# A change to a kernel

A Trainium2 kernel in raw Bass. Each change is traced through the code before it is run; then its result is given, and at the end why.

## The inputs

From the reference program:

~~~python
D_MODEL = 1024
BATCH = 1
SEQ = 256
DEPTH = 4
CHUNK = 64
N_MIXERS = 3
EPS = 1e-6
DSA_HEADS = 16
DSA_HEAD_DIM = D_MODEL // DSA_HEADS
IDX_HEADS = 8
IDX_DIM = 64
TOPK_MAX = 256
Q_BLOCK = CHUNK
DSA_IN = 3 * D_MODEL + IDX_HEADS * IDX_DIM + IDX_DIM + IDX_HEADS
NEG_INF = -1e30
RWKV_HEAD = 64
RWKV_HEADS = D_MODEL // RWKV_HEAD
LORA_DECAY = 64
LORA_A = 64
LORA_GATE = 128
GN_EPS = 64e-5
S5_GROUP = 16
S5_GROUPS = D_MODEL // S5_GROUP
S5_STATE = 64
DT_MIN = 1e-3
DT_MAX = 1e-1
D_FF = 2816
CONV_W = 3
N_A = (DEPTH + 2) // 3
N_B = (DEPTH + 1) // 3
N_C = DEPTH // 3
kernel_name = 'hybrid_dsa_rwkv7_s5_convffn'
~~~

The reference program's inputs, by name, type and shape:

~~~text
x: float32 [1, 256, 1024]
norm_mix: float32 [4, 1024]
norm_ffn: float32 [4, 1024]
dsa_w_in: float32 [2, 1024, 3656]
dsa_q_norm: float32 [2, 64]
dsa_k_norm: float32 [2, 64]
dsa_kidx_norm: float32 [2, 64]
dsa_w_out: float32 [2, 1024, 1024]
rwkv_mu: float32 [1, 6, 1024]
rwkv_w_rkv: float32 [1, 3, 1024, 1024]
rwkv_w0: float32 [1, 1024]
rwkv_w1: float32 [1, 1024, 64]
rwkv_w2: float32 [1, 64, 1024]
rwkv_a0: float32 [1, 1024]
rwkv_a1: float32 [1, 1024, 64]
rwkv_a2: float32 [1, 64, 1024]
rwkv_g1: float32 [1, 1024, 128]
rwkv_g2: float32 [1, 128, 1024]
rwkv_k_k: float32 [1, 1024]
rwkv_k_a: float32 [1, 1024]
rwkv_r_k: float32 [1, 16, 64]
rwkv_ln_g: float32 [1, 1024]
rwkv_ln_b: float32 [1, 1024]
rwkv_w_out: float32 [1, 1024, 1024]
s5_a_re: float32 [1, 64, 64]
s5_a_im: float32 [1, 64, 64]
s5_log_step: float32 [1, 64]
s5_b_re: float32 [1, 64, 64, 16]
s5_b_im: float32 [1, 64, 64, 16]
s5_c_re: float32 [1, 64, 16, 64]
s5_c_im: float32 [1, 64, 16, 64]
s5_d: float32 [1, 1024]
s5_w_glu: float32 [1, 1024, 2048]
s5_b_glu: float32 [1, 2048]
ffn_w_up: float32 [4, 1024, 5632]
ffn_conv_w: float32 [4, 3, 5632]
ffn_conv_b: float32 [4, 5632]
ffn_w_down: float32 [4, 2816, 1024]
~~~

## The kernel

This version passes the check below. Parts that the changes do not touch are left out, as marked.

~~~python
from contextlib import ExitStack
import numpy as np
import concourse.bass as bass
from concourse import mybir
ALU = mybir.AluOpType
ACT = mybir.ActivationFunctionType
AX_X = mybir.AxisListType.X
F32 = mybir.dt.float32
F32R = mybir.dt.float32r
P = 128
D = 1024
T = 256
DEPTH = 4
DC = D // P
TT = T // P
# ... lines 16 to 19 left out
IDX_HEADS = 8
# ... lines 21 to 23 left out
FC = F // P
MASKED = -1e30
TAKEN = -3e38
TILE = 256
# ... lines 28 to 38 left out
S5_L = 8
S5_N = T // S5_L
S5_G = 64
S5_C = 16
S5_H = S5_G // 2
S5_Q = S5_H // 4
TWO_PI = 6.283185307179586
PAR = {}
# ... lines 47 to 55 left out
    PAR[_name] = (_n, _rows)
    _n += _rows
PAR_ROWS = _n
PAR_BLOCKS = -(-PAR_ROWS // P)
# ... lines 60 to 66 left out
class Marks:
    def __init__(self, sem):
        self.sem, self.n = sem, 0
    def mark(self, ins):
        ins.then_inc(self.sem, 1)
        self.n = self.n + 1
        return self.n
class Plan:
# ... lines 75 to 80 left out
        self.half = {}
# ... lines 82 to 95 left out
    def fill(self, key, bank):
        self.fills[bank] += 1
        self.bank[key] = (bank, self.fills[bank])
# ... lines 99 to 107 left out
    for L in layers:
# ... lines 109 to 138 left out
def trunk(nc, A, out, layers=(0, 1, 2, 3)):
    plan = make_plan(layers)
    ctx = ExitStack()
    with ctx:
        sems = {}
        def sem(*name):
            if name not in sems:
                sems[name] = ctx.enter_context(nc.semaphore("_".join(str(x) for x in name)))
            return sems[name]
        def sb(name, *shape):
            return ctx.enter_context(nc.sbuf_tensor(name, [P, *shape], F32))
        xT = sb("xT", DC, T)
        ring = sb("ring", NSLOT, SLOT)
        par = sb("par", PAR_BLOCKS * P)
        ident = sb("ident", P)
        mean_all = sb("mean_all", P)
        mean_head = sb("mean_head", P)
        sum_head = sb("sum_head", P)
# ... lines 157 to 162 stand in the diff
        chunk_decay = sb("chunk_decay", DC, NCH)
        causal = sb("causal", P)
        half_pi = sb("half_pi", 1)
        eps = sb("eps", 3)
        area_at = -(-nc.sbuf_base // 64) * 64
        def placed(name, slot, shape, dtype=F32R):
            return nc.alloc_sbuf_tensor_at(name, [P, *shape], dtype, offset=area_at + int(slot * 2048) * 4)
        work = placed("work", 0, [20, 2048], F32)
# ... lines 171 to 178 left out
        psum = ctx.enter_context(nc.psum_tensor("psum", [P, 8, 512], F32))
        banks = [psum[:, i, :] for i in range(8)]
        def slot_view(s, a, b):
            return work[:, s, 0:a * b].rearrange("p (a b) -> p a b", a=a)
        def col(name, i=0, r=0):
            i += PAR[name][0]
            return par[:, i:i + 1] if isinstance(r, int) else par[:, bass.ds(r * ROUND + i, 1)]
# ... lines 186 to 206 left out
        hT = slot_view(16, DC, T)
        sq = [slot_view(8, DC, T), slot_view(13, DC, T)]
        def updates(L, ffn=0):
            return 4 * (1 + 2 * layers.index(L) + ffn)
        freed = {}
        for L in layers:
# ... lines 213 to 276 left out
        def round_weights(act, key, *blocks, r=0):
            n = plan.split[key]
            w = landed(act, key, r)
            for b in blocks or range(2):
                if n >= NSPLIT:
                    (wait_used if b else wait_half)(act, plan.split_tiles[n - NSPLIT], r)
                raw, high, _ = split_part(key, b, w)
                act.activation(high, raw, ACT.Copy).then_inc(sem("w_rounded", b), 1)
        def rest_of_weights(eng, key, b, r=0):
            n = plan.split[key]
            w = ring[:, plan.tile[key][1], :].rearrange("p (k n) -> p k n", n=TILE)
            raw, high, low = split_part(key, b, w)
# ... lines 289 to 313 left out
        def round_early(act, n, m):
# ... lines 315 to 317 left out
            for c in (2 * m, 2 * m + 1):
                act.activation(early_parts[n % 2][0][:, c, :], xT[:, c, :], ACT.Identity,
                               scale=gain_col(n, c)).then_inc(sem("early_rounded"), 1)
# ... lines 321 to 361 left out
        def norm_scale(dve, n, gain, L, then=lambda c: None):
# ... lines 363 to 381 left out
        def norm_index(L, ffn):
            return 2 * layers.index(L) + ffn
        def wait_h(eng, n, c=DC - 1):
            eng.wait_ge(sem("h_ready"), DC * n + c + 1)
        def wait_split_h(pe, n, c=DC - 1):
            pe.wait_ge(sem("h_split"), DC * h_splits(n) + c + 1)
        def project(pe, key, x, ready=None, halfway=None):
            wait_free(pe, key)
            parts = {}
            for k, b in chunks_and_blocks(DC, ready):
# ... lines 392 to 397 left out
                out_, start, stop = bank_of(key)[:, b * T:(b + 1) * T], k == 0 and (b == 0 or not ready), k == DC - 1
# ... lines 399 to 423 left out
        def add_residual(dve, L, s):
            for m in range(4):
# ... lines 426 to 429 left out
                dve.tensor_tensor(pair, pair, bank_of((L, s, m))[:, :].rearrange("p (a b) -> p a b", a=2),
                                  ALU.add).then_inc(sem("x_ready"), 1)
                dve.wait_ge(sem("x_ready"), updates(L) + m + 1)
                split_early(dve, norm_index(L, 1), m)
                add_squares(dve, norm_index(L, 1), m)
            ahead(rest_of_weights, dve, (L, s, 3), 0)
        def add_down(dve, L):
            for m in range(4):
# ... lines 438 to 444 stand in the diff
                pair = xT[:, 2 * m:2 * m + 2, :]
                sums = psum[:, DOWN_BANKS[m]:DOWN_BANKS[m] + 2, :]
                if m < 3:
                    vector_step.mark(dve.tensor_tensor(pair, pair, sums[:, :, T:2 * T], ALU.add))
                    dve.wait_ge(vector_step.sem, vector_step.n)
                dve.tensor_tensor(pair, pair, sums[:, :, 0:T], ALU.add).then_inc(sem("x_ready"), 1)
# ... lines 451 to 464 left out
        def send(sp, key, pieces, r=0):
            slot = plan.tile[key][1]
            wait_slot(sp, key, r)
            dst = ring[:, slot, :].rearrange("p (k n) -> p k n", n=TILE)
# ... lines 469 to 522 left out
        def before_s5(L):
            return L + 1 in layers and (L + 1) % 3 == 2
# ... lines 525 to 582 left out
        def mlp_act(act, L):
# ... lines 584 to 586 left out
            def pair(j, r):
                if j == 0:
                    ahead(round_weights, act, (L, "up", 1))
                for h in range(2):
# ... lines 591 to 596 left out
                    for b in range(2):
                        c = h * FC + 2 * j + b
                        act.activation(conv[:, j % 3, h, b, :], bank_of(key)[:, b * T:(b + 1) * T], ACT.Identity,
                                       bias=col("ffn_conv_b", c + L * 2 * FC, r),
                                       scale=col("ffn_conv_w", c + (L * 3 + 2) * 2 * FC, r)).then_inc(sem("tap2_done"), 1)
# ... lines 602 to 618 left out
        def at(c, r, n=2):
# ... lines 620 to 637 left out
        def scale_bank(dve, key, done, out_=None):
# ... lines 639 to 701 left out
        HG = 4
# ... lines 703 to 778 left out
            def turn(u):
                qt, g, nk = unit(u)
                pe.wait_ge(sem("prob_normed"), u + 1 + since("prob_normed", L))
                if u:
                    pe.wait_ge(sem("pt_copied"), before(u) + since("pt_copied", L))
                for i in range(HG * nk):
                    mm = pe.transpose(banks[4 + i // 4][:, (i % 4) * P:(i % 4 + 1) * P],
                                      prob[:, u % 2, i * P:(i + 1) * P], ident[:, :])
                mm.then_inc(sem("pt_full"), 1)
# ... lines 788 to 816 left out
                pe.wait_ge(sem("par_ready"), 3)
# ... lines 818 to 979 left out
        def dsa_dve(dve, L):
            j = L // 3
            step = vector_step
            def then(ins):
                dve.wait_ge(step.sem, step.mark(ins))
# ... lines 985 to 1083 left out
            for g in range(GROUPS):
# ... lines 1085 to 1087 left out
                dve.tensor_tensor(pair, banks[VALUE_BANK[g]][:, :], high.bitcast(F32), ALU.subtract).then_inc(sem("o_split"), 1)
# ... lines 1089 to 1100 left out
        big = flat[:, 0:4 * 2048].rearrange("p (h s t) -> p h s t", h=DC, s=4)
        PT_all = flat[:, 0:4 * 2048].rearrange("p (h z) -> p h z", h=DC)[:, :, 0:2 * NCH * HALF].rearrange(
# ... lines 1103 to 1109 stand in the diff
        hidden = work[:, 7, 0:512]
        csum, e_prev, e_in, e_neg = (slot_view(i, DC, T) for i in (17, 18, 19, 13))
        kk, kk_sq = slot_view(5, DC, T), slot_view(8, DC, T)
# ... lines 1113 to 1118 left out
        AT, KA, KR, BR, BN = range(5)
        MM = [group(p, 0, 2560).rearrange("p (w h s t) -> p w h s t", w=4, h=2, t=CH) for p in (0, 1)]
# ... lines 1121 to 1160 left out
        def strip(i):
            return slice(CH * i, CH * (i + 1))
        def tokens(w, i):
            t = w % 2 * P + i * CH
# ... lines 1165 to 1170 stand in the diff
            def lora_first():
                key = (L, "lora1", 0)
# ... lines 1173 to 1252 left out
            def products(s):
                def run(G):
                    if s == 1:
                        pe.wait_ge(sem("nat_done"), 4 * (G + 1))
                    for w in range(4):
                        for i in range(2):
                            hp, c = 2 * G + w // 2, tokens(w, i)
                            a_at, r_at = hp * 4 * T + c.start, 4 * 2048 + hp * T + c.start
                            for h in range(2):
                                r = half_rows(h)
                                both = flat[r, a_at:a_at + 2 * (r_at - a_at)].rearrange("p (x c) -> p x c", x=2)[:, :, 0:CH]
                                mm = pe.matmul(bank4(G)[2 * h + s - 1][strip(i), w * P:(w + 1) * P], big[r, hp, s, c], both,
                                               start=True, stop=True)
                    mm.then_inc(sem("products_full"), 1)
                return run
# ... lines 1268 to 1415 left out
                spread(q)
            for m in range(4):
# ... lines 1418 to 1423 stand in the diff
                act.activation(dst, bank_of((L, s, i))[:, :].rearrange("p (a b) -> p a b", a=2),
                               ACT.Copy).then_inc(sem("rkv_ready"), 1)
            def sigmoids(s, dst, b0):
                for i in range(4):
                    key = (L, s, i)
                    wait_full(act, key)
                    for b in range(2):
                        act.activation(dst[:, 2 * i + b, :], bank_of(key)[:, b * T:(b + 1) * T], ACT.Sigmoid,
                                       bias=col(b0, 2 * i + b)).then_inc(sem("wa_ready"), 1)
# ... lines 1433 to 1531 left out
        def rwkv_pool(pool, L):
# ... lines 1533 to 1548 left out
            for c in range(DC):
                pool.tensor_scalar(gT[:, c, :], gT[:, c, :], col("rwkv_ln_g", c), None, ALU.mult).then_inc(sem("gates_done"), 1)
# ... lines 1551 to 1556 left out
        def rwkv_dve(dve, L):
            step = vector_step
# ... lines 1559 to 1579 stand in the diff
            dve.wait_ge(sem("mixed"), 6 * DC)
            dve.wait_ge(sem("rkv_ready"), 4)
# ... lines 1582 to 1593 left out
            for c in range(DC):
                ins = dve.tensor_tensor_scan(csum[:, c, :], chunk_reset[:, :], sg[:, c, :], 0.0, ALU.mult, ALU.add)
                if c < DC - 1:
                    ins.then_inc(step.sem, 1)
                    step.n += 1
            ins.then_inc(sem("csum_done"), 1)
            dve.wait_ge(sem("csum_done"), 1)
            dve.tensor_tensor(e_prev[:, :, :], csum[:, :, :], sg[:, :, :], ALU.subtract).then_inc(sem("csum_done"), 1)
# ... lines 1602 to 1635 left out
            def mask_products(part):
                def run(G):
                    p = G % 2
                    dve.wait_ge(sem("products_full"), 6 * (G // 2) + 2 * part + G % 2 + 1)
                    for h in range(2):
                        bank = group_banks(G)[:, 2 * h + part % 2, :]
                        if part < 2:
                            dst = MM[p][:, :, h, AT:BR + 1:3, :] if part == 0 else MM[p][:, :, h, KA:KR + 1, :]
                            src, mask = bank.rearrange("p (w s t) -> p w s t", w=4, s=2), blocks[:, 0:2, :].unsqueeze(1)
                            mask = mask.to_broadcast([P, 4, 2, CH])
                        else:
                            dst, src = Tm[p][:, :, h], bank[:, 0:T].rearrange("p (x t n) -> p t x n", x=2, t=TT)
# ... lines 1648 to 1740 left out
        GW = S5_L * S5_C
        QG = S5_Q * GW
        FB, GC = (flat[:, i * 8192:(i + 1) * 8192].rearrange("p (q r g z) -> p q r g z", q=4, r=2, z=GW) for i in (0, 1))
        TZ = FB
        h_tok = work[:, 9, :].rearrange("p (h g s c) -> p h g s c", h=2, s=S5_L, c=S5_C)
        y_tok = work[:, 8, :].rearrange("p (h s g c) -> p h s g c", h=2, s=S5_L, c=S5_C)
        u_all = work[:, 10, :].rearrange("p (q h g n) -> p q h g n", q=4, h=2, n=S5_N)
        FT = work[:, 11, :].rearrange("p (i g r h q) -> p i g r h q", i=4, g=2, r=2, q=HALF)
        b_raw, c_raw = (work[:, 12, i * 1024:(i + 1) * 1024].rearrange("p (r g c) -> p r g c", r=2, c=S5_C) for i in (0, 1))
        V_all = work[:, 9, :].rearrange("p (q r z) -> p q r z", q=4, r=2)
        grid = [work[:, 13, i * 1024:(i + 1) * 1024].rearrange("p (g n) -> p g n", n=S5_N) for i in (0, 1)]
# ... lines 1752 to 1761 stand in the diff
        glu_gate = work[:, 4, :].rearrange("p (i t) -> p i t", t=T)
        glu_out = work[:, 5, 0:1024].rearrange("p (i t) -> p i t", t=T)
        def small(i, n=1):
            return work[:, 6, i * S5_H:(i + n) * S5_H]
        def table(i, n):
            return small(i, n).rearrange("p (k g) -> p k g", g=S5_H)
        A_RE, A_IM, STEP, SIGMA, TH, TURNS, ANGLE, CO_ARG, DEN, B_RE, B_IM, TMP = range(12)
# ... lines 1769 to 1775 stand in the diff
            for i in range(8):
                send_plain(sp, (L, "glu", i), A["s5_w_glu"][0], (i % 2) * D + (i // 2) * TILE)
        def s5_load(pool, L, part):
            if part == 0:
                pool.wait_ge(sem("x_ready"), updates(L) - 4)
            for gh in range(2):
                r, g = half_rows(gh), slice(gh * S5_H, (gh + 1) * S5_H)
                if part == 0:
                    pool.dma_start(work[r, 6, STEP * S5_H:(STEP + 1) * S5_H],
                                   A["s5_log_step"][0:1, g].to_broadcast([HALF, S5_H])).then_inc(sem("s5_in", 0), 16)
                for v, name in enumerate(("re", "im")):
                    if part == 0:
                        pool.dma_start(a_rows[:, v, r], A[f"s5_a_{name}"][0, g]).then_inc(sem("s5_in", 0), 16)
                    if part == 1:
                        pool.dma_start(c_rows[:, v, :, r],
                                       A[f"s5_c_{name}"][0, g].rearrange("(b g) c p -> (g c) b p", b=4)).then_inc(sem("s5_in", 1), 16)
# ... lines 1792 to 1797 stand in the diff
                rest_of_weights(pool, (L, "glu", i), 1)
            for i in range(8):
                ahead(rest_of_weights, pool, (L, "glu", i), 1)
        def s5_exponentials(act, part):
            if part == 0:
                for v in range(2):
                    act.wait_ge(sem("params_turned"), 1 + v + 1)
                    act.activation(c_raw[:, v].rearrange("p g c -> p (g c)"), banks[7 - v][:, :],
                                   ACT.Copy).then_inc(sem("c_ready"), 1)
                act.wait_ge(sem("s5_in", 0), 16 * S5_DMAS[0])
                act.activation(small(STEP), small(STEP), ACT.Exp).then_inc(sem("powers_ready"), 1)
            if part == 1:
                act.wait_ge(sem("angles_ready"), 1)
                for k in range(S5_L):
                    for first, s in ((MAG_N, -1.0), (MAG_P, 1.0)):
                        act.activation(small(first + k), small(SIGMA), ACT.Exp, scale=s * (k + 1)).then_inc(sem("powers_ready"), 1)
                act.wait_ge(sem("angles_ready"), 2)
                size = scalar_step.mark(act.activation(small(CO_ARG), small(ANGLE), ACT.Abs))
                act.activation(small(U_IM), small(ANGLE), ACT.Sin).then_inc(sem("powers_ready"), 1)
                act.wait_ge(scalar_step.sem, size)
                act.activation(small(U_RE), small(CO_ARG), ACT.Sin, bias=half_pi[:, 0:1],
                               scale=-1.0).then_inc(sem("powers_ready"), 1)
        def s5_act(act, L):
            act.wait_ge(sem("x_ready"), updates(L))
# ... lines 1822 to 1849 stand in the diff
                pair = y_s5[:, 2 * m:2 * m + 2, :]
                act.wait_ge(scalar_step.sem, scalar_step.mark(act.activation(pair, pair, ACT.Gelu_apprx_tanh)))
                act.activation(x_high[:, 2 * m:2 * m + 2, :], pair, ACT.Copy).then_inc(sem("gelu_rounded"), 1)
            for m in range(4):
                ahead(round_weights, act, (L, "glu", 2 * m))
                wait_full(act, (L, "glu", 2 * m + 1))
                for b in range(2):
                    c = 2 * m + b
                    act.activation(glu_gate[:, c, :], bank_of((L, "glu", 2 * m + 1))[:, b * T:(b + 1) * T], ACT.Sigmoid,
                                   bias=col("s5_b_glu", DC + c)).then_inc(sem("glu_gate"), 1)
# ... lines 1860 to 1875 left out
        def s5_pe(pe, L):
            n = norm_index(L, 0)
            for gh in range(2):
                wait_h(pe, n, 4 * gh + 3)
# ... lines 1880 to 1884 left out
                mm.then_inc(sem("h_full"), 1)
            for gh in range(2):
                pe.wait_ge(sem("htok_done"), 2 * gh + 2)
# ... lines 1888 to 1901 stand in the diff
                    for v in range(2):
                        at = (2 * e + v) * P
                        mm = pe.transpose(banks[FT_BANKS[i % len(FT_BANKS)]][:, at:at + P], FB[:, q, v, g0 + e], ident[:, :])
# ... lines 1905 to 1919 stand in the diff
                pe.wait_ge(sem("ft_done"), 4 * q + 4)
                if q:
                    pe.wait_ge(sem("v_turned"), q)
                for g in range(S5_Q):
                    for v in range(2):
                        for gh in range(2):
                            at = v * T + g * S5_N
                            mm = pe.matmul(banks[7][half_rows(gh), at:at + S5_N], FT[:, g // 2, g % 2, v, gh],
# ... lines 1928 to 1939 stand in the diff
                for half in range(2):
                    for g in range(half * 4, half * 4 + 4):
                        for v in range(2):
# ... lines 1943 to 1949 stand in the diff
            for q in range(4):
# ... lines 1951 to 1958 stand in the diff
                pe.wait_ge(sem("ytok_done"), 3 + gh)
# ... lines 1960 to 1966 stand in the diff
            for i in range(8):
                project(pe, (L, "glu", i), (x_high, x_low),
                        (lambda c: pe.wait_ge(sem("gelu_split"), c // 2 + 1)) if i == 0 else None)
        def s5_math(dve):
            step = vector_step
            def then(ins):
                dve.wait_ge(step.sem, step.mark(ins))
            def tt(out_, x, y, op):
                then(dve.tensor_tensor(out_, x, y, op))
            def ts(out_, x, a, b, op0, op1):
                then(dve.tensor_scalar(out_, x, a, b, op0, op1))
            def complex_product(re, im, a, b, t):
                tt(t, a[1], b[1], ALU.mult)
                tt(re, a[0], b[0], ALU.mult)
                tt(re, re, t, ALU.subtract)
                tt(t, a[1], b[0], ALU.mult)
# ... lines 1983 to 1995 stand in the diff
                    then(dve.scalar_tensor_tensor(out=small(L8_IM), in0=small(L8_RE), scalar=2.0, in1=small(L8_IM),
                                                  op0=ALU.mult, op1=ALU.mult))
                    tt(small(L8_RE), small(TURNS), small(TMP), ALU.subtract)
# ... lines 1999 to 2037 left out
            if part == 5:
# ... lines 2039 to 2045 stand in the diff
                x, y = (table(v, 1).to_broadcast([P, S5_L, S5_H]) for v in (x, y))
                tt(dst, table(U_RE, S5_L), x, ALU.mult)
                tt(table(GROW, S5_L), table(U_IM, S5_L), y, ALU.mult)
                tt(dst, dst, table(GROW, S5_L), (ALU.add, ALU.subtract)[part - 6])
                tt(dst, dst, table(MAG_N, S5_L), ALU.mult)
            if part == 8:
                then(dve.memset(grid[0][:, :, 0:1], 1.0))
                then(dve.memset(grid[1][:, :, 0:1], 0.0))
# ... lines 2054 to 2090 stand in the diff
            def turned_in(q):
# ... lines 2092 to 2132 stand in the diff
                rest_of_weights(dve, (L, "glu", i), 0)
            for c in range(DC):
                gh, q = divmod(c, 4)
                dve.wait_ge(sem("yt_full"), gh + 1)
# ... lines 2137 to 2143 stand in the diff
                dve.wait_ge(sem("gelu_rounded"), m + 1)
                dve.tensor_tensor(x_low[:, pair, :], y_s5[:, pair, :], x_high[:, pair, :].bitcast(F32),
                                  ALU.subtract).then_inc(sem("gelu_split"), 1)
            for m in range(4):
                ahead(rest_of_weights, dve, (L, "glu", 2 * m), 0)
                wait_full(dve, (L, "glu", 2 * m))
                dve.wait_ge(sem("glu_gate"), 2 * m + 2)
                for b in range(2):
                    c = 2 * m + b
                    ins = dve.scalar_tensor_tensor(out=glu_out[:, 2 * (m % 2) + b, :],
# ... lines 2154 to 2158 left out
                ins.then_inc(sem("glu_ready"), 1)
                dve.wait_ge(sem("glu_ready"), m + 1)
                pair = xT[:, 2 * m:2 * m + 2, :]
                dve.tensor_tensor(pair, pair, glu_out[:, 2 * (m % 2):2 * (m % 2) + 2, :],
                                  ALU.add).then_inc(sem("x_ready"), 1)
# ... lines 2164 to 2201 left out
            def then(ins):
                pool.wait_ge(step.sem, step.mark(ins))
# ... lines 2204 to 2223 left out
            def then(ins):
                pool.wait_ge(step.sem, step.mark(ins))
# ... lines 2226 to 2272 left out
        def copy_late_params(dve):
            dve.wait_ge(sem("par_full"), 2)
            for b in range(2):
# ... lines 2276 to 2281 stand in the diff
                dve.tensor_copy(xT[:, 2 * m:2 * m + 2, :].rearrange("p a b -> p (a b)"),
                                banks[m][:, :]).then_inc(sem("x_ready"), 1)
# ... lines 2284 to 2287 left out
            dve.tensor_copy(par[:, 0:EARLY_BLOCKS * P], banks[4][:, 0:EARLY_BLOCKS * P]).then_inc(sem("par_ready"), 1)
# ... lines 2289 to 2298 left out
        def store_act(act):
            for m in range(4):
                act.wait_ge(sem("x_turned"), 4 + m + 1)
                act.activation(out_tok[:, :, 2 * m * P:(2 * m + 2) * P],
                               banks[m][:, :].rearrange("p (b n) -> p b n", b=TT), ACT.Copy).then_inc(sem("out_ready"), 1)
# ... lines 2304 to 2312 left out
            act.wait_ge(sem("par_ready"), 1)
# ... lines 2314 to 2322 left out
            def then(c):
                if c == 3:
                    ahead(rest_of_weights, dve, (L, "i", 0), 0)
                if c == 5:
                    scale_bank(dve, (L, "i", 0), sem("qi_ready"), qiT[:, 0:2, :])
                if c == DC:
                    scale_bank(dve, (L, "i", 1), sem("qi_ready"), qiT[:, 2:4, :])
            return then
        def second_pair(dve, L):
            def then(c):
                if c == 3:
                    ahead(rest_of_weights, dve, (L, "up", 0), 0)
# ... lines 2335 to 2387 left out
        def _(dve):
            load_dve(dve)
            for L in layers:
                if layers.index(L) == 0:
                    start_dve(dve)
                if L % 3 == 0:
                    norm_scale(dve, norm_index(L, 0), "norm_mix", L, queries(dve, L))
# ... lines 2395 to 2400 stand in the diff
                [dsa_dve, rwkv_dve, s5_dve][L % 3](dve, L)
                norm_scale(dve, norm_index(L, 1), "norm_ffn", L, second_pair(dve, L))
# ... lines 2403 to 2418 left out
~~~

## The check

Each version is built for the chip and then run in the instruction-level simulator with its race detector on. The run must end, and the outputs must be finite and agree with the reference within bounds. A version can fail by a data race, a semaphore race, a deadlock, NaN or inf, wrong values, a read of memory that it has not written, or a refusal by the build. The simulator fills memory that was never written with NaN and refuses most reads of bytes that still belong to an earlier tile. The race detector takes semaphore waits and drains, with what follows from them, as order. Queue order serves between TensorE's matmuls and transposes, except in the row-tile case below; on another engine it does not order a compute instruction's write after an earlier compute instruction's read, whatever the distance. It also counts as data races, when nothing orders them, two engines on one PSUM bank and 32-partition quadrant, reads included; two matmuls from different row tiles of one tiling mode into one bank and quadrant; and two Pool instructions in which different Q7 cores both read or both write the same 16 partitions, the cores being counted from each operand's start partition. A wait on an engine's compute instruction covers its earlier compute instructions. Most reads of SBUF or PSUM bytes last written under another tensor's name are refused, padding included.

## Change 1, to the kernel above

~~~diff
--- before.py
+++ after.py
@@ -157,6 +157,7 @@
         centre_head = sb("centre_head", P)
         rstd = sb("rstd", T)
         warm = sb("warm", 2 * DEPTH)
+        mu_rest = sb("mu_rest", 6 * DC)
         blocks = sb("blocks", 8, CH)
         chunk_reset = sb("chunk_reset", T)
         head_eye = sb("head_eye", HALF)
@@ -438,7 +439,7 @@
                 for g in range(3):
                     if (m, g) != (3, 2):
                         ahead(rest_of_weights, dve, (L, "down", m, g), 0)
-                    if before_s5(L):
+                    if before_s5(L) and 3 * m + g < LAST_PART:
                         s5_tables(dve, 3 * m + g)
                 for b in range(2):
                     wait_full(dve, (L, "down", m, b))
@@ -1103,7 +1104,6 @@
             "p h (s c j) -> p h s c j", s=2, j=HALF)
         rT, bonus, gT, y0T = (slot_view(i, DC, T) for i in (4, 5, 6, 7))
         y_gated = slot_view(11, DC, T)
-        dh = slot_view(8, DC, T)
         MIXES = "kwagrv"
         mixed = dict(zip(MIXES, (slot_view(i, DC, T) for i in (9, 17, 18, 19, 10, 11))))
         kraw, sg, aT = (slot_view(i, DC, T) for i in (12, 14, 15))
@@ -1165,6 +1165,8 @@
             return slice(t, t + CH)
         def half_rows(h):
             return slice(HALF * h, HALF * h + HALF)
+        def mu_at(s, c):
+            return "rkvwag".index(s) * DC + c
         def rwkv_pe(pe, L):
             def mix_ready(s, c):
                 pe.wait_ge(sem("mixed"), MIXES.index(s) * DC + c + 1)
@@ -1418,6 +1420,16 @@
                 project(pe, (L, "o", m), (x_high, x_low),
                         (lambda c: pe.wait_ge(sem("y_split"), c // 2 + 1)) if m == 0 else None)
         def rwkv_act(act, L):
+            def own_part(s, c):
+                act.activation(mixed[s][:, c, :], hT[:, c, :], ACT.Identity,
+                               scale=mu_rest[:, mu_at(s, c):mu_at(s, c) + 1]).then_inc(sem("own_part"), 1)
+            act.wait_ge(sem("par_ready"), 4)
+            for c in range(DC):
+                wait_h(act, norm_index(L, 0), c)
+                own_part("k", c)
+            for s in MIXES[1:]:
+                for c in range(DC):
+                    own_part(s, c)
             def copy_out(s, i):
                 wait_full(act, (L, s, i))
                 dst = big[:, 2 * i:2 * i + 2, 3, :] if s == "v" else (rT if s == "r" else kraw)[:, 2 * i:2 * i + 2, :]
@@ -1559,21 +1571,17 @@
             n = norm_index(L, 0)
             def then(ins):
                 dve.wait_ge(step.sem, step.mark(ins))
-            def difference(c):
-                wait_h(dve, n, c)
-                step.mark(dve.tensor_tensor(dh[:, c, 1:T], hT[:, c, 0:T - 1], hT[:, c, 1:T], ALU.subtract))
-                step.mark(dve.tensor_scalar(dh[:, c, 0:1], hT[:, c, 0:1], -1.0, None, ALU.mult))
-                return step.n
             def mix(s, c):
-                dve.scalar_tensor_tensor(out=mixed[s][:, c, :], in0=dh[:, c, :],
-                                         scalar=col("rwkv_mu", "rkvwag".index(s) * DC + c),
-                                         in1=hT[:, c, :], op0=ALU.mult, op1=ALU.add).then_inc(sem("mixed"), 1)
+                later = mixed[s][:, c, 1:T]
+                dve.wait_ge(sem("own_part"), MIXES.index(s) * DC + c + 1)
+                dve.scalar_tensor_tensor(out=later, in0=hT[:, c, 0:T - 1], scalar=col("rwkv_mu", mu_at(s, c)),
+                                         in1=later, op0=ALU.mult, op1=ALU.add).then_inc(sem("mixed"), 1)
             def first_mix(c):
-                if c:
-                    made = difference(c - 1)
-                    dve.wait_ge(step.sem, made)
-                    mix("k", c - 1)
+                if c > 1:
+                    wait_h(dve, n, c - 2)
+                    mix("k", c - 2)
             norm_scale(dve, n, "norm_mix", L, first_mix)
+            mix("k", DC - 1)
             for s in MIXES[1:]:
                 for c in range(DC):
                     mix(s, c)
@@ -1752,10 +1760,8 @@
         cos_n, sin_n = (work[:, 13, i * 1024:(i + 1) * 1024].rearrange("p (q z) -> p q z", q=4) for i in (0, 1))
         coef = work[:, 14, 0:1024].rearrange("p (v k g) -> p v k g", v=4, k=S5_L)
         grid_tmp = work[:, 14, 1024:1536]
-        fill_tmp = work[:, 14, 1024:2048]
-        with_cos, with_sin = (work[:, 8, i * 512:(i + 1) * 512].rearrange("p (r z) -> p r z", r=2) for i in (0, 1))
+        with_cos = work[:, 8, 0:512].rearrange("p (r z) -> p r z", r=2)
         decay8 = work[:, 15, 0:1024].rearrange("p (q z) -> p q z", q=4)
-        Z_all = work[:, 15, 1024:2048].rearrange("p (b r z) -> p b r z", b=2, r=2)
         c_rows = flat[:, 11 * 2048 + 512:11 * 2048 + 1536].rearrange("p (r b z) -> p r b z", r=2, b=4)
         a_rows = flat[0:S5_H, 5 * 2048 + 1024:5 * 2048 + 1280].rearrange("p (v z) -> p v z", v=2)
         y_s5 = slot_view(0, DC, T)
@@ -1769,7 +1775,16 @@
         U_RE, U_IM, GROW, MAG_N, MAG_P, L8_RE, L8_IM = 12, 20, 28, 36, 44, 52, 53
         FB_RE, FB_IM, GC_RE, GC_IM = range(4)
         S5_DMAS = (6, 4, 4)
-        FT_BANKS = (4, 5, 6)
+        LAST_PART = 11
+        FT_BANKS = (4, 5)
+        U_BANKS = (4, 5, 7, 0)
+        Y_BANKS = ((0, 1), (4, 5))
+        YT_BANKS = ((2, 3, 6, 7), (0, 1, 4, 5))
+        near_coef = banks[6].rearrange("p (b v k g) -> p b v k g", b=2, v=4, k=S5_L)
+        turned_a, turned_b = (banks[i].rearrange("p (r z) -> p r z", r=2) for i in (2, 3))
+        second_terms = [[work[:, s, a:a + 1024] for s, a in pair] for pair in (((14, 1024), (8, 1024)), ((18, 0), (18, 1024)))]
+        FILLS = 8
+        ON_POOL = FILLS - 1
         def strip_n(q):
             return slice(S5_N * q, S5_N * (q + 1))
         def send_s5(sp, L):
@@ -1792,6 +1807,13 @@
                     if part == 2:
                         pool.dma_start(b_raw[r, v], A[f"s5_b_{name}"][0, g].rearrange("g p c -> p g c")).then_inc(sem("s5_in", 2), 16)
         def s5_pool(pool, L):
+            for f in range(ON_POOL):
+                q, lag = divmod(f, 2)
+                for v in range(2):
+                    out_ = (FB, GC)[lag][:, q, v].rearrange("p g z -> p (g z)")
+                    pool.wait_ge(sem("fill_products"), 4 * f + 2 * v + 2)
+                    pool.tensor_tensor(out_, out_, second_terms[f % 2][v],
+                                       ALU.add if v != lag else ALU.subtract).then_inc(sem("fill_added"), 1)
             for i in range(NSPLIT):
                 if i == 1:
                     pool.wait_ge(sem("x_state"), 4)
@@ -1822,28 +1844,44 @@
             act.activation(decay8.rearrange("p q (g n) -> p (q g) n", n=S5_N),
                            small(MAG_P + S5_L - 1).unsqueeze(2).to_broadcast([P, S5_H, S5_N]),
                            ACT.Copy).then_inc(sem("decay_filled"), 1)
+            def mask_lags(k):
+                q, g0 = k // 2, k % 2 * 4
+                act.wait_ge(sem("lag_full"), k + 1)
+                lags = psum[:, 0:2, :].rearrange("p h (g t c) -> p t h g c", g=4, t=S5_L)
+                for t in range(S5_L):
+                    c = slice(t * S5_C, (t + 1) * S5_C)
+                    act.activation(TZ[:, q, :, g0:g0 + 4, c], lags[:, t], ACT.Identity,
+                                   scale=causal[:, t * S5_C:t * S5_C + 1]).then_inc(sem("lag_masked"), 1)
             for i in range(4):
                 act.wait_ge(sem("h_full"), i // 2 + 1)
                 gh, s = i // 2, slice(i % 2 * 4, i % 2 * 4 + 4)
                 act.activation(h_tok[:, gh, :, s, :].rearrange("p g s c -> p s g c"),
                                banks[i][:, :].rearrange("p (s g c) -> p s g c", s=4, c=S5_C), ACT.Copy).then_inc(sem("htok_done"), 1)
             act.wait_ge(sem("u_full"), 1)
-            for i in range(2):
-                act.activation(u_all[:, 2 * i:2 * i + 2].rearrange("p q h g n -> p q (h g n)"), psum[:, 4 + 2 * i:6 + 2 * i, :],
-                               ACT.Copy).then_inc(sem("u_done"), 1)
+            for q, n in ((0, 2), (2, 1), (3, 1)):
+                act.activation(u_all[:, q:q + n].rearrange("p q h g n -> p q (h g n)"),
+                               psum[:, U_BANKS[q]:U_BANKS[q] + n, :], ACT.Copy).then_inc(sem("u_done"), 1)
             for i in range(16):
                 act.wait_ge(sem("ft_turned"), i + 1)
                 if i >= 4:
                     act.wait_ge(sem("v_full"), i // 4)
                 act.activation(FT[:, i % 4].rearrange("p g r h q -> p (g r h q)"), banks[FT_BANKS[i % len(FT_BANKS)]][:, :],
                                ACT.Copy).then_inc(sem("ft_done"), 1)
-                if i in (9, 11):
-                    round_weights(act, (L, "glu", (i - 9) // 2))
+                if i == 7:
+                    mask_lags(0)
+                    mask_lags(1)
+                if i == 9:
+                    round_weights(act, (L, "glu", 0))
+                if i == 11:
+                    for k in range(2, 6):
+                        mask_lags(k)
+            act.wait_ge(sem("fill_added"), 2 * FILLS)
+            round_weights(act, (L, "glu", 1))
             for half in range(2):
                 act.wait_ge(sem("s5_y_full"), half + 1)
                 for gh in range(2):
                     act.activation(y_tok[:, gh, :, half * 4:half * 4 + 4].rearrange("p s g c -> p g s c"),
-                                   banks[2 * gh + half][:, :].rearrange("p (g s c) -> p g s c", g=4, s=S5_L),
+                                   banks[Y_BANKS[gh][half]][:, :].rearrange("p (g s c) -> p g s c", g=4, s=S5_L),
                                    ACT.Copy).then_inc(sem("ytok_done"), 1)
             for m in range(4):
                 act.wait_ge(sem("ys5_done"), 2 * m + 2)
@@ -1888,14 +1926,14 @@
                 for g in range(S5_Q):
                     for q in range(4):
                         r, at = strip_n(q), gh * T + g * S5_N
-                        mm = pe.transpose(banks[4 + q][:, at:at + S5_N],
+                        mm = pe.transpose(banks[U_BANKS[q]][:, at:at + S5_N],
                                           h_tok[r, gh, g].rearrange("p s c -> p (s c)"), ident[r, r])
             mm.then_inc(sem("u_full"), 1)
-            pe.wait_ge(sem("u_done"), 2)
+            pe.wait_ge(sem("u_done"), 3)
             def turned_table(i):
                 q, g0 = i // 4, i % 4 * 2
                 if i % 4 == 0:
-                    pe.wait_ge(sem("fb_done"), q + 1)
+                    pe.wait_ge(sem("fill_added"), 2 * (2 * q + 1))
                 if i >= len(FT_BANKS):
                     pe.wait_ge(sem("ft_done"), i - len(FT_BANKS) + 1)
                 for e in range(2):
@@ -1905,15 +1943,17 @@
                 mm.then_inc(sem("ft_turned"), 1)
             def lag_tables(k):
                 q, g0 = k // 2, k % 2 * 4
-                if k % 2 == 0:
-                    pe.wait_ge(sem("gc_done"), q + 1)
-                if k >= 2:
-                    pe.wait_ge(sem("toeplitz"), k - 1)
+                if k == 6:
+                    pe.wait_ge(sem("fill_added"), 2 * FILLS)
+                elif k % 2 == 0:
+                    pe.wait_ge(sem("fill_added"), 2 * (2 * q + 2))
+                if k:
+                    pe.wait_ge(sem("lag_masked"), S5_L * min(k, 6) + max(k - 6, 0))
                 for e in range(4):
                     for v in range(2):
                         for gh in range(2):
                             r = half_rows(gh)
-                            mm = pe.matmul(banks[2 * (k % 2) + gh][:, e * GW:(e + 1) * GW], FB[r, q, v, g0 + e],
+                            mm = pe.matmul(banks[gh][:, e * GW:(e + 1) * GW], FB[r, q, v, g0 + e],
                                            GC[r, q, v, g0 + e], start=v == 0, stop=v == 1)
                 mm.then_inc(sem("lag_full"), 1)
             def states(q):
@@ -1928,12 +1968,12 @@
                                            u_all[:, q, gh, g], start=True, stop=True)
                 mm.then_inc(sem("v_full"), 1)
             def from_inputs():
-                pe.wait_ge(sem("toeplitz"), 8)
+                pe.wait_ge(sem("lag_masked"), S5_L * 6 + 2)
                 for g in range(S5_Q):
                     for gh in range(2):
                         for q in range(4):
                             at = g % 4 * GW
-                            pe.matmul(banks[2 * gh + g // 4][strip_n(q), at:at + GW], u_all[:, q, gh, g], TZ[:, q, gh, g],
+                            pe.matmul(banks[Y_BANKS[gh][g // 4]][strip_n(q), at:at + GW], u_all[:, q, gh, g], TZ[:, q, gh, g],
                                       start=g % 4 == 0, stop=False, skip_group_check=True)
             def from_states():
                 pe.wait_ge(sem("x_state"), 4)
@@ -1943,7 +1983,7 @@
                             for q in range(4):
                                 for gh in range(2):
                                     r, at = half_rows(gh), g % 4 * GW
-                                    mm = pe.matmul(banks[2 * gh + g // 4][strip_n(q), at:at + GW],
+                                    mm = pe.matmul(banks[Y_BANKS[gh][g // 4]][strip_n(q), at:at + GW],
                                                    V_all[r, q, v, g * S5_N:(g + 1) * S5_N], GC[r, q, v, g], start=False,
                                                    stop=v == 1, skip_group_check=True)
                     mm.then_inc(sem("s5_y_full"), 1)
@@ -1951,8 +1991,8 @@
                 for i in range(4 * q, 4 * q + 4):
                     turned_table(i)
                 states(q)
-                lag_tables(2 * q)
-                lag_tables(2 * q + 1)
+                for k in ((), (0, 1), (2, 3, 4, 5), (6, 7))[q]:
+                    lag_tables(k)
             from_inputs()
             from_states()
             for gh in range(2):
@@ -1960,7 +2000,7 @@
                 for s in range(S5_L):
                     for q in range(4):
                         r, at = strip_n(q), s * S5_N
-                        mm = pe.transpose(banks[4 * (1 - gh) + q][:, at:at + S5_N],
+                        mm = pe.transpose(banks[YT_BANKS[gh][q]][:, at:at + S5_N],
                                           y_tok[r, gh, s].rearrange("p g c -> p (g c)"), ident[r, r])
                 mm.then_inc(sem("yt_full"), 1)
             pe.wait_ge(sem("ys5_done"), 8)
@@ -1983,13 +2023,18 @@
                 tt(im, a[0], b[1], ALU.mult)
                 tt(im, im, t, ALU.add)
             return then, tt, ts, complex_product
-        def s5_tables(dve, part):
+        def s5_tables(dve, part, halves=(0, 1)):
             then, tt, ts, complex_product = s5_math(dve)
-            def double(have):
+            def double(have, halves=(0, 1)):
                 n = slice(have, 2 * have)
                 factor = [small(x).unsqueeze(2).to_broadcast([P, S5_H, have]) for x in (L8_RE, L8_IM)]
-                complex_product(grid[0][:, :, n], grid[1][:, :, n], [x[:, :, 0:have] for x in grid], factor,
-                                grid_tmp[:, 0:S5_H * have].rearrange("p (g n) -> p g n", n=have))
+                x = [x[:, :, 0:have] for x in grid]
+                t = grid_tmp[:, 0:S5_H * have].rearrange("p (g n) -> p g n", n=have)
+                for half in halves:
+                    dst = grid[half][:, :, n]
+                    tt(t, x[1], factor[1 - half], ALU.mult)
+                    tt(dst, x[0], factor[half], ALU.mult)
+                    tt(dst, dst, t, (ALU.subtract, ALU.add)[half])
                 if 2 * have < S5_N:
                     tt(small(TMP), small(L8_IM), small(L8_IM), ALU.mult)
                     tt(small(TURNS), small(L8_RE), small(L8_RE), ALU.mult)
@@ -2039,7 +2084,8 @@
                 then(dve.tensor_copy(small(L8_RE), small(U_RE + S5_L - 1)))
                 then(dve.tensor_copy(small(L8_IM), small(U_IM + S5_L - 1)))
                 tt(coef[:, GC_RE], table(MAG_P, S5_L), table(U_RE, S5_L), ALU.mult)
-                tt(coef[:, GC_IM], table(MAG_P, S5_L), table(U_IM, S5_L), ALU.mult)
+                then(dve.scalar_tensor_tensor(out=coef[:, GC_IM], in0=table(MAG_P, S5_L), scalar=-1.0, in1=table(U_IM, S5_L),
+                                              op0=ALU.mult, op1=ALU.mult))
             if part in (6, 7):
                 x, y = ((B_RE, B_IM), (B_IM, B_RE))[part - 6]
                 dst = coef[:, (FB_RE, FB_IM)[part - 6]]
@@ -2054,37 +2100,43 @@
                 double(1)
                 double(2)
             if part >= 9:
-                double(2 ** (part - 7))
+                double(2 ** (part - 7), halves)
         def s5_dve(dve, L):
             step = vector_step
             then, tt, ts, complex_product = s5_math(dve)
-            def fill(dst, raw, q, c_re, c_im, signal_):
+            def products(f):
+                q, lag = divmod(f, 2)
+                dst, raw = ((FB, b_raw), (GC, c_raw))[lag]
                 g = slice(q * S5_Q, (q + 1) * S5_Q)
                 shape = [P, S5_Q, S5_L, S5_C]
                 re, im = (raw[:, v, g].unsqueeze(2).to_broadcast(shape) for v in (0, 1))
-                x, y = (coef[:, v, :, g].rearrange("p k g -> p g k").unsqueeze(3).to_broadcast(shape) for v in (c_re, c_im))
-                out_ = [dst[:, q, v].rearrange("p g (k c) -> p g k c", k=S5_L) for v in (0, 1)]
-                t = fill_tmp.rearrange("p (g k c) -> p g k c", g=S5_Q, k=S5_L)
-                step.mark(dve.tensor_tensor(out_[0], re, x, ALU.mult))
-                tt(t, im, y, ALU.mult)
-                step.mark(dve.tensor_tensor(out_[0], out_[0], t, ALU.subtract))
-                tt(out_[1], re, y, ALU.mult)
-                tt(t, im, x, ALU.mult)
-                if dst is GC:
-                    ins = dve.scalar_tensor_tensor(out=out_[1], in0=out_[1], scalar=-1.0, in1=t, op0=ALU.mult,
-                                                   op1=ALU.subtract)
-                else:
-                    ins = dve.tensor_tensor(out_[1], out_[1], t, ALU.add)
-                ins.then_inc(sem(signal_), 1)
-                dve.wait_ge(sem(signal_), q + 1)
+                near = near_coef[:, q % 2] if f else coef[:, :, :, g]
+                x, y = (near[:, 2 * lag + v].rearrange("p k g -> p g k").unsqueeze(3).to_broadcast(shape) for v in (0, 1))
+                outs = [dst[:, q, v].rearrange("p g (k c) -> p g k c", k=S5_L) for v in (0, 1)]
+                terms = [t.rearrange("p (g k c) -> p g k c", g=S5_Q, k=S5_L) for t in second_terms[f % 2]]
+                if f >= 2:
+                    dve.wait_ge(sem("fill_added"), 2 * (f - 1))
+                for out_, a, b in ((outs[0], re, x), (terms[0], im, y), (outs[1], re, y), (terms[1], im, x)):
+                    dve.tensor_tensor(out_, a, b, ALU.mult).then_inc(sem("fill_products"), 1)
+            def coefs(q):
+                if q == 0:
+                    dve.wait_ge(sem("h_full"), 1)
+                if q >= 2:
+                    dve.wait_ge(sem("fill_products"), 8 * (q - 1))
+                then(dve.tensor_copy(near_coef[:, q % 2], coef[:, :, :, q * S5_Q:(q + 1) * S5_Q]))
+            def add_last():
+                dve.wait_ge(sem("fill_products"), 4 * FILLS)
+                for v in range(2):
+                    out_ = GC[:, 3, v].rearrange("p g z -> p (g z)")
+                    dve.tensor_tensor(out_, out_, second_terms[1][v],
+                                      (ALU.add, ALU.subtract)[v]).then_inc(sem("fill_added"), 1)
             def toeplitz(k):
                 q, g0 = k // 2, k % 2 * 4
-                at = 2 * (k % 2)
                 dve.wait_ge(sem("lag_full"), k + 1)
-                dve.tensor_tensor(TZ[:, q, :, g0:g0 + 4], psum[:, at:at + 2, :].rearrange("p h (g z) -> p h g z", g=4),
+                dve.tensor_tensor(TZ[:, q, :, g0:g0 + 4], psum[:, 0:2, :].rearrange("p h (g z) -> p h g z", g=4),
                                   causal[:, :].unsqueeze(1).unsqueeze(1).to_broadcast([P, 2, 4, GW]),
-                                  ALU.mult).then_inc(sem("toeplitz"), 1)
-            def turn(src, q):
+                                  ALU.mult).then_inc(sem("lag_masked"), 1)
+            def turn(src, q, with_sin):
                 for dst, x in ((with_cos, cos_n), (with_sin, sin_n)):
                     step.mark(dve.tensor_tensor(dst, src, x[:, q].unsqueeze(1).to_broadcast([P, 2, T]), ALU.mult))
                 dve.wait_ge(step.sem, step.n)
@@ -2092,41 +2144,50 @@
                 dve.wait_ge(sem("v_full"), q + 1)
                 if q:
                     dve.wait_ge(sem("x_state"), q)
-                turn(banks[7].rearrange("p (r z) -> p r z", r=2), q)
-                V = V_all[:, q]
-                dve.tensor_tensor(V[:, 0], with_cos[:, 0], with_sin[:, 1], ALU.add).then_inc(step.sem, 1)
+                turn(banks[7].rearrange("p (r z) -> p r z", r=2), q, turned_a)
+                dve.tensor_tensor(turned_b[:, 0], with_cos[:, 0], turned_a[:, 1], ALU.add).then_inc(step.sem, 1)
                 step.n += 1
-                dve.tensor_tensor(V[:, 1], with_cos[:, 1], with_sin[:, 0], ALU.subtract).then_inc(sem("v_turned"), 1)
-            def scan(q):
-                V, Z = V_all[:, q], Z_all[:, q % 2]
-                step.mark(dve.memset(Z[:, :, 0:1], 0.0))
+                dve.tensor_tensor(turned_b[:, 1], with_cos[:, 1], turned_a[:, 0], ALU.subtract).then_inc(sem("v_turned"), 1)
                 dve.wait_ge(step.sem, step.n)
                 dve.wait_ge(sem("v_turned"), q + 1)
+            def scan(q):
+                V, Z = V_all[:, q], turned_a
+                step.mark(dve.memset(Z[:, :, 0:1], 0.0))
                 for v in range(2):
-                    ins = dve.tensor_tensor_scan(Z[:, v, 1:T], V[:, v, 0:T - 1], decay8[:, q, 0:T - 1], 0.0, ALU.add, ALU.mult)
-                    if v == 0:
-                        step.mark(ins)
-                    else:
-                        dve.wait_ge(step.sem, step.mark(ins))
-                turn(Z, q)
-                step.mark(dve.tensor_tensor(V[:, 0], with_cos[:, 0], with_sin[:, 1], ALU.subtract))
+                    step.mark(dve.tensor_tensor_scan(Z[:, v, 1:T], turned_b[:, v, 0:T - 1], decay8[:, q, 0:T - 1], 0.0,
+                                                     ALU.add, ALU.mult))
                 dve.wait_ge(step.sem, step.n)
-                dve.tensor_tensor(V[:, 1], with_cos[:, 1], with_sin[:, 0], ALU.add).then_inc(sem("x_state"), 1)
+                turn(Z, q, turned_b)
+                step.mark(dve.tensor_tensor(V[:, 0], with_cos[:, 0], turned_b[:, 1], ALU.subtract))
+                dve.wait_ge(step.sem, step.n)
+                dve.tensor_tensor(V[:, 1], with_cos[:, 1], turned_b[:, 0], ALU.add).then_inc(sem("x_state"), 1)
+            s5_tables(dve, LAST_PART, (1,))
             dve.wait_ge(sem("c_ready"), 2)
             dve.wait_ge(sem("s5_in", 2), 16 * S5_DMAS[2])
             dve.wait_ge(sem("decay_filled"), 1)
             dve.memset(decay8.rearrange("p q (g n) -> p (q g) n", n=S5_N)[:, :, S5_N - 1:S5_N], 0.0).then_inc(step.sem, 1)
             step.n += 1
-            for q in range(4):
-                fill(FB, b_raw, q, FB_RE, FB_IM, "fb_done")
-                if q:
-                    turned_in(q - 1)
-                    scan(q - 1)
-                    toeplitz(2 * q - 2)
-                    toeplitz(2 * q - 1)
-                fill(GC, c_raw, q, GC_RE, GC_IM, "gc_done")
+            products(0)
+            coefs(0)
+            products(1)
+            coefs(1)
+            products(2)
+            turned_in(0)
+            scan(0)
+            products(3)
+            coefs(2)
+            products(4)
+            turned_in(1)
+            scan(1)
+            products(5)
+            coefs(3)
+            products(6)
+            products(7)
+            add_last()
+            turned_in(2)
+            scan(2)
+            toeplitz(6)
             turned_in(3)
-            toeplitz(6)
             toeplitz(7)
             scan(3)
             for i in range(NSPLIT):
@@ -2137,7 +2198,7 @@
                 dve.scalar_tensor_tensor(
                     out=y_s5[:, c, :].rearrange("p (n s) -> p n s", s=S5_L),
                     in0=hT[:, c, :].rearrange("p (n s) -> p n s", s=S5_L), scalar=col("s5_d", c),
-                    in1=banks[4 * (1 - gh) + q][:, 0:T].rearrange("p (s n) -> p n s", s=S5_L),
+                    in1=banks[YT_BANKS[gh][q]][:, 0:T].rearrange("p (s n) -> p n s", s=S5_L),
                     op0=ALU.mult, op1=ALU.add).then_inc(sem("ys5_done"), 1)
             for m in range(4):
                 pair = slice(2 * m, 2 * m + 2)
@@ -2276,6 +2337,9 @@
                 first = EARLY_BLOCKS + 4 * b
                 n = min(4, PAR_BLOCKS - first)
                 dve.tensor_copy(par[:, first * P:(first + n) * P], banks[5 + b][:, 0:n * P]).then_inc(sem("par_ready"), 1)
+            first_mu = PAR["rwkv_mu"][0]
+            dve.tensor_scalar(mu_rest[:, :], par[:, first_mu:first_mu + 6 * DC], -1.0, 1.0, ALU.mult,
+                              ALU.add).then_inc(sem("par_ready"), 1)
         def load_dve(dve):
             for m in range(4):
                 dve.wait_ge(sem("x_turned"), m + 1)
@@ -2395,6 +2459,7 @@
                     if layers.index(L) == 0:
                         copy_late_params(dve)
                 if L % 3 == 2:
+                    s5_tables(dve, LAST_PART, (0,))
                     norm_scale(dve, norm_index(L, 0), "norm_mix", L)
                 if L % 3:
                     dve.wait_ge(sem("constants"), 3)
~~~

### Trace

1. Hunks in order.
- `mu_rest` adds 48 floats per partition. `add_down` skips part 11, and `dh` is removed.
- `mu_at` is added. ACT `own_part` writes `mixed`. DVE `mix` adds in place, and `first_mix` lags by two.
- S5 placement: `fill_tmp` and `Z_all` go. `near_coef` takes bank 6, `turned_a` and `turned_b` take banks 2 and 3. `second_terms` uses slots 14, 8 and 18. The bank tables change.
- Pool adds fills 0..6 through `fill_products`/`fill_added`. ACT masks lags 0..5 through `lag_masked`. `u_done` now reaches 3.
- PE waits are renumbered, with lag tables on banks 0 and 1.
- `double` takes halves. `GC_IM` is negated. DVE has `products`, `coefs`, `add_last` and a new order.
- `copy_late_params` makes `mu_rest` and increments `par_ready`. Part 11, half 0, runs before the S5 norm.

2. RWKV arithmetic. `own_part` gives (1-mu)h[t]. `mix` adds mu·h[t-1] on columns 1..255, and column 0 stays (1-mu)h[0], as the old `-1.0` column gave. `first_mix(2)` mixes block 0, `first_mix(8)` mixes block 6, and `mix("k", DC - 1)` closes block 7. Is h[7] ready there? `dve.wait_ge(sem("own_part"), ... c + 1)` follows ACT's `wait_h(act, ..., c)`, which closes it. Whether ACT may write the mixed slots that early depends on omitted earlier readers.

3. `mu_rest` reads `par` right after two `tensor_copy` instructions, with no DVE wait between. The Trainium skill's VectorE page says the pipeline DRAIN does not make a same-engine read after write safe. Does the read touch those copies? They write columns from `EARLY_BLOCKS * P` on. The position of `rwkv_mu` in `PAR` is left out. If it lies in the early blocks, these copies are not involved. This stays an open risk, not a proof. The increment itself is number 4, and ACT waits for 4.

4. Grid halves. Part 11 calls `double(16, ...)`. Half 0 computes x0·re - x1·im and half 1 computes x0·im + x1·re, both from columns 0:16, which neither half changes. With 2·16 = 32, L8 is not updated. `grid_tmp` needs 32·16 = 512 floats and has 512. The values agree with the old product.

5. Signs of the fills. FB: v=0 subtracts and v=1 adds, giving re·x - im·y and re·y + im·x. For GC, y is now negated. v=0 adds im·(-y). v=1 has -re·y minus im·x, equal to the old scalar -1 form. `add_last` uses add then subtract on `second_terms[1]`, and f=7 is odd. All match.

6. Operands. `products` reads SBUF `raw` and PSUM `near_coef`. `turn` reads one PSUM tensor and one SBUF table. The adds read `with_cos` (SBUF) and `turned_a` or `turned_b`. So no VectorE instruction has two PSUM tensor inputs. Pool operands are `out_` in `flat` and `second_terms`, both SBUF. Each Pool add works over the same partitions in all operands.

7. Banks. U transposes use 4, 5, 7, 0. Bank 0 was emptied before `pe.wait_ge(sem("htok_done"), 2 * gh + 2)` passed with 2. ACT's reads of banks 7 and 6 (`c_ready`) precede `htok_done` on ACT, and DVE waits `c_ready` 2 before writing `near_coef`. Lag tables on bank 0 follow `u_done` 3. `turned_a` and `turned_b` are first written after `v_full` 1, which follows the `h_tok` copies. Y banks 4 and 5 follow `ft_done` 16 in `states(3)`. YT banks 2, 3, 6, 7 follow `x_state` 4 and `ytok_done` 3. No conflict appears.

8. Deadlock. PE q=0: `fill_added` 2, from f=0. q=1: 6, from f=2, whose products precede `turned_in(0)`. Lags 0,1 need 4; lag 1 also needs `lag_masked` 8, which ACT gives after i=7. q=2: 10, from f=4, issued before `turned_in(1)`. Lags 2..5 need 8 and 12, with masks 16, 24, 32, 40 from ACT after i=11. q=3: PE passes `states(3)` after `v_turned` 3, lag 6 waits 48 masks, `toeplitz(6)` gives 49, lag 7 follows, then 50. No cycle is found.

9. `lag_masked` has two incrementing engines. DVE's first increment follows `lag_full` 7, which PE issues only after `lag_masked` 48. ACT's 48 are therefore complete, and this sharing is ordered.

10. `fill_added` also has two. Pool gives 14 increments (f=0..6, two each) and DVE gives 2 in `add_last`. What orders DVE's pair after Pool's 13th and 14th? `products(7)` runs `dve.wait_ge(sem("fill_added"), 2 * (f - 1))`, which is 12. `add_last` then waits `fill_products` 4·8 = 32, incremented only by DVE. Neither line covers Pool's f=6 adds. With Pool at 12, the two DVE increments alone raise the semaphore to 14.

11. Who waits for 14? `turned_table(12)`: q=3, `pe.wait_ge(sem("fill_added"), 2 * (2 * q + 1))` = 14. It then transposes `FB[:, 3, v, ...]`, which Pool finishes in f=6. Could another wait order PE after Pool f=6? PE has earlier waited `fill_added` 12, and also waits `ft_done` 11, `lag_masked` up to 40 and the `v_turned` values of `states`. None depends on f=6. `add_last` can start while Pool is still adding f=6, since Pool needs only `fill_products` 26 and 28. So the wait can be met by different increments.

12. The other waits on `fill_added`. Values up to 12 are met only by Pool, since DVE itself waited for 12 first. The value 16 needs every increment. Only 14 is ambiguous. By typical speed Pool probably finishes first, as four DVE products lie between, so values may be right in one run. That is timing, not order.

13. Forecast. The arithmetic, banks and progress of the waits hold. The ambiguous 14 on `fill_added` exists on every schedule as a missing order, and the detector should report it as a semaphore race. The unordered `FB` read is its consequence. The `mu_rest` read of `par` would be a data race only if `rwkv_mu` sits in the late blocks, so it ranks second.

Verdict before the run: it fails with a semaphore race (chance of passing: 10 in 100).

### Result

The version failed with a semaphore race.

~~~text
SemaphoreRace: PE (I-11327) waits for semaphore $136 fill_added >= 14, which can be met by Pool (I-1274) (incremented it to 13), Pool (I-1276) (incremented it to 14) and also by DVE (I-18001) (incremented it to 15), DVE (I-18002) (incremented it to 16): on hardware the wait may pass after either.
~~~

## Trying a fix

Steps 10 and 11 found it: PE's `fill_added` wait for 14 counts Pool's 13th and 14th increments, while DVE's pair in `add_last` is ordered only after 12. DVE must first wait for all Pool fills. Step 3's same-engine read of `par` may lack a wait too.

~~~diff
--- before.py
+++ after.py
@@ -2127,4 +2127,5 @@
             def add_last():
                 dve.wait_ge(sem("fill_products"), 4 * FILLS)
+                dve.wait_ge(sem("fill_added"), 2 * ON_POOL)
                 for v in range(2):
                     out_ = GC[:, 3, v].rearrange("p g z -> p (g z)")
@@ -2339,4 +2340,5 @@
                 dve.tensor_copy(par[:, first * P:(first + n) * P], banks[5 + b][:, 0:n * P]).then_inc(sem("par_ready"), 1)
             first_mu = PAR["rwkv_mu"][0]
+            dve.wait_ge(sem("par_ready"), 3)
             dve.tensor_scalar(mu_rest[:, :], par[:, first_mu:first_mu + 6 * DC], -1.0, 1.0, ALU.mult,
                               ALU.add).then_inc(sem("par_ready"), 1)
~~~

DVE's two increments now follow Pool's fourteen, so they are ordered after everything PE's wait counts. Pool's fill 6 needs only products issued before `add_last`, so no cycle arises. The `par_ready` wait uses the three earlier increments and orders the copies before `mu_rest`. The remaining risk is a hidden race in the early `mixed` writes or the reused slots, whose other users are left out. Chance of passing: 68 in 100.

The patched version passed the check.

The run confirms that the shared `fill_added` is now ordered; the patched version was not run on a chip. The first hunk cures the fault. It gives up the overlap of `add_last` with Pool's fill 6, which a semaphore of DVE's own, with the waits for 16 adapted, would keep. The `par_ready` hunk guesses at left-out lines: the place of `rwkv_mu`. No run tested it alone, so its need is not proven.

## Why change 1 failed

The rule comes from the message: where different increments can meet a wait, it is a semaphore race. An increment that the wait does not count is safe when it is ordered after the wait, or after the increments counted in it. Before the change no such sharing arose: DVE wrote both tables and alone raised `fb_done` and `gc_done`.

A chip can be harmed: PE could transpose `FB[:, 3]` while Pool is still adding. The Trainium skill's architecture page has engines run in parallel and synchronize only through semaphores. Wrong values on a chip are possible, not run.

The trace in hindsight. The forecast was right, for the right cause. Steps 10 and 11 decided it. Two details beside the cause are false. Step 8 has the 16 masks that lag 2 waits for come from ACT after i=11, but `mask_lags(0)` and `mask_lags(1)` give all 16 after i=7; only 24 and up come after i=11. Step 6 has `products` read PSUM `near_coef`, but `products(0)` reads `coef` in SBUF. Neither changes its step's conclusion. Step 3 rested on the omitted place of `rwkv_mu`. The patched version adds a wait there, so its pass does not tell whether the read of `par` was a race without it. Step 2 left earlier readers of the mixed slots to omitted lines; the patched version keeps those early writes, and the check raised nothing there.

To carry over. When an engine joins another in raising one semaphore, take each waited value that does not need every increment and check that the newcomer's first increment is ordered after the wait or after every older increment counted in it. Here DVE was ordered only after 12, while a wait asked for 14.
